# A change to a kernel

A Trainium2 kernel in raw Bass. Each change is traced through the code before it is run; then its result is given, and at the end why.

## The inputs

From the reference program:

~~~python
D_MODEL = 1024
BATCH = 1
SEQ = 512
DEPTH = 2
DEC_BATCH = 8
DEC_SEQ = 1
PAST_LEN = 2048
PAGE_SIZE = 128
N_MIXERS = 2
N_MLA_LAYERS = (DEPTH + 1) // 2
N_POOL_LAYERS = DEPTH // 2
EPS = 1e-6
N_HEADS = 8
QK_NOPE_DIM = 128
QK_ROPE_DIM = 64
V_HEAD_DIM = 128
Q_LORA_RANK = 384
KV_LORA_RANK = 256
CACHE_ROW = KV_LORA_RANK + QK_ROPE_DIM
ROPE_THETA = 10000.0
ATTN_SCALE = (QK_NOPE_DIM + QK_ROPE_DIM) ** -0.5
Q_BLOCK = 128
POOL_WINDOWS = (2, 4, 8, 16)
POOL_GROUPS = len(POOL_WINDOWS)
POOL_GROUP_DIM = D_MODEL // POOL_GROUPS
POOL_STATE_LEN = max(POOL_WINDOWS) - 1
PEER_HEADS = 8
PEER_N_KEYS = 128
PEER_N_EXPERTS = PEER_N_KEYS * PEER_N_KEYS
PEER_TOPK = 16
PEER_QUERY_DIM = 256
PEER_HALF = PEER_QUERY_DIM // 2
PEER_BLOCK = 128
PAGE_POOL_NUM = 5
PAGE_POOL_DEN = 4
kernel_name = 'hybrid_mla_pool_peer_adaln_step'
~~~

The reference program's inputs, by name, type and shape:

~~~text
x_prompt: float32 [1, 512, 1024]
x_sample: float32 [8, 1, 1024]
c_prompt: float32 [1, 1024]
c_sample: float32 [8, 1024]
cache_mla: float32 [1, 160, 128, 320]
state_pool: float32 [1, 8, 15, 1024]
page_table: int32 [8, 16]
norm_mix: float32 [2, 1024]
norm_ffn: float32 [2, 1024]
w_ada: float32 [2, 1024, 6144]
b_ada: float32 [2, 6144]
w_mla_in: float32 [1, 1024, 704]
g_q_lat: float32 [1, 384]
g_kv_lat: float32 [1, 256]
w_uq: float32 [1, 384, 1536]
w_uk: float32 [1, 256, 8, 128]
w_uv: float32 [1, 256, 8, 128]
g_qn_nope: float32 [1, 128]
g_qn_rope: float32 [1, 64]
g_kn_nope: float32 [1, 128]
g_kn_rope: float32 [1, 64]
w_mla_out: float32 [1, 1024, 1024]
w_pool: float32 [1, 4, 256, 256]
pool_scale: float32 [1, 1024]
w_peer_q: float32 [2, 1024, 2048]
peer_subkeys: float32 [2, 8, 2, 128, 128]
peer_u: float32 [2, 16384, 1024]
peer_v: float32 [2, 16384, 1024]
~~~

## The kernel

This version passes the check below. Parts that the changes do not touch are left out, as marked.

~~~python
from contextlib import ExitStack
import numpy as np
import concourse.bass as bass
from concourse import mybir
F32 = mybir.dt.float32
U32 = mybir.dt.uint32
I32 = mybir.dt.int32
ALU = mybir.AluOpType
ACT = mybir.ActivationFunctionType
AX_X = mybir.AxisListType.X
P = 128
D = 1024
DC = D // P
SEQ = 512
NT = SEQ // P
NS = 8
NC = NS + 1
PAST = 2048
PAGE = 128
NPG = PAST // PAGE
DEPTH = 2
EPS = 1e-6
NH = 8
NOPE, ROPE, VD = 128, 64, 128
QH = NOPE + ROPE
QL, KL = 384, 256
QLC, KLC = QL // P, KL // P
ROW = KL + ROPE
ZW = QL + KL + ROPE
SCALE = float(QH) ** -0.5
# ... lines 31 to 33 left out
PH = 8
NK = 128
TOPK = 16
PEER_HALF = 128
# ... lines 38 to 40 left out
LOWEST = -3.0e38
GRP = 2
# ... lines 43 to 45 left out
WK = DC * 2 * NK + 2 * NK
# ... lines 47 to 79 left out
def decoder_step(nc, T, O):
    ctx = ExitStack()
    with ctx:
# ... lines 83 to 85 left out
        def sem(name):
            if name not in sems:
                sems[name] = ctx.enter_context(nc.semaphore(name))
            return sems[name]
        ada_rows = nc.dram_tensor("ada_rows", (DEPTH, NC, ADA), F32, kind="Internal").ap()
        W = 12240
        x_tok = sb("x_tok", [P, NT + 1, D])
        big = sb("big", [P, 16384])
        ring = sb("ring", [P, 8, D])
        mod_mix = sb("mod_mix", [P, 3, D])
# ... lines 96 to 100 left out
        tiny = sb("tiny", [P, 64])
        newton = sb("newton", [P, 48])
        ones = sb("ones", [P, P])
        ident = small[:, 0:P]
# ... lines 105 to 120 left out
        w_ukT_at = pos[0]
# ... lines 122 to 157 left out
        probs = [hT[:, 0:SEQ], hT[:, SEQ:2 * SEQ], work[:, latT_at:latT_at + SEQ]]
        score_bank = lambda h: pb[(0, 1, 3)[h % 3]]
        PGRP = 4
        keep = sb("keep", [P, 256])
        own_dram = nc.dram_tensor("own_scores", (NS, NH), F32, kind="Internal").ap()
# ... lines 163 to 166 left out
        s_own = keep[0:1, 192:256]
        pos[0] = 0
        mod_ffn = region(work, 3 * D, W).rearrange("p (m n) -> p m n", m=3)
# ... lines 170 to 175 left out
        cached_own = region(work, KL, W)
        mod_row = cached_all[:, 0:3 * D].rearrange("p (m n) -> p m n", m=3)
# ... lines 178 to 199 left out
        kss = region(big, NPG * NH, 16384)
        krn = region(big, NPG * NH, 16384)
        krt = region(big, NPG * NH, 16384)
        sc_s = region(big, (NPG + 1) * NH, 16384).rearrange("p (g h) -> p g h", g=NPG + 1)
        ps_s = region(big, (NPG + 1) * NH, 16384).rearrange("p (g h) -> p g h", g=NPG + 1)
        ctx_s = region(big, KLC * NH * NS, 16384).rearrange("p (c h s) -> p c h s", c=KLC, h=NH)
# ... lines 206 to 210 left out
        ctx_n = [rot[:, :, :].rearrange("p a b -> p (a b)"), causal]
# ... lines 212 to 220 left out
        cand = region(big, 2 * NK, 16384)
        hits = region(big, 2 * NK, 16384)
        cachedT = region(big, 3 * P, 16384)
        assert pos[0] <= w_uk_at
# ... lines 225 to 231 stand in the diff
        w_out_late = [wk[(i + 1) % 2][:, 0:2 * D].rearrange("p (h n) -> p h n", h=2) for i in range(4)]
        ring_flat = ring[:, :, :].rearrange("p a n -> p (a n)")
        slot += [ring_flat[:, i * 2 * D:(i + 1) * 2 * D] for i in range(4)]
        hid_rep = mod_smp[:, 0:2, :]
        slot += [mod_mix[:, 0:2, :].rearrange("p a n -> p (a n)")]
        hid = [hbuf[:, 0, :], hbuf[:, 1, :], hbuf[:, 2, :], mod_mix[:, 2, :]]
        hid_s, hid_8 = hid[0], hid[1]
        state, pool_gain_s = hid[2], h_keep
        dT = hT
        pb = [ctx.enter_context(nc.psum_tensor(f"bank{i}", [P, 512], F32)) for i in range(8)]
        tokens = lambda t: P if t < NT else NS
        S0, S1 = 2 * NT, 2 * NT + 1
        order = [0, 1, 2, 3, 4, 5, 6, S0, 7, S1]
        TILE_TURNS, SMP_TURNS = KK // GRP, TOPK // GRP // 2
        opens = {}
        at_turn = []
        for i_, n_ in enumerate(order):
# ... lines 249 to 263 stand in the diff
        for q_ in range(NT):
            for h_ in range(PH):
                for at_, (a_, part_) in zip(PART_AT[q_], PARTS):
                    ranks[head_turn(q_, h_) + at_] = (2 * q_ + a_, h_, part_)
        smp_open = {S0: opens[6], S1: opens[7] + 12}
        for n_ in (S0, S1):
            for part_ in range(4):
# ... lines 271 to 277 stand in the diff
        busy = set(range(41, 46))
        for n_ in range(1, S0):
            busy |= set(range(opens[n_] - 2, opens[n_] + 1))
# ... lines 281 to 305 left out
        class Turns:
            def __init__(self, eng, own):
                self.eng, self.own, self.n, self.given = eng, own, {}, {}
            def next(self, name, unit=1, times=1):
                self.n[name] = self.n.get(name, 0) + unit * times
                self.eng.wait_ge(sem(name), self.n[name])
            def done(self, ins, name=None):
                name = name or self.own
                self.given[name] = self.given.get(name, 0) + 1
                ins.then_inc(sem(name), 1)
                self.eng.wait_ge(sem(name), self.given[name])
            def mark(self, ins, name):
                self.given[name] = self.given.get(name, 0) + 1
                ins.then_inc(sem(name), 1)
                return self.given[name]
        for name in ("first_in", "first_set", "value_ps", "value_out", "value_ready", "own_used", "o_ready0", "o_ready1", "x_in", "consts_in", "c_in", "ada_used", "ada_row", "ada_out0", "ada_out1", "table_in", "mix_w_in0", "mix_w_in1", "mix_w_in2", "mix_w_in3", "mix_w_in4", "out_w_in", "gains_in", "rot_in",
                     "mods_in", "pool_in", "state_in", "rows_out", "own_out", "own_in",
                     "y_out", "state_out", "dve_step", "act_step", "slot_turn", "gain_s_in", "pool_gain_in", "smp_mods_in", "link_done", "wait_done", "rank_step", "smp_step", "gate_in", "smp_gate_in", "wk_in0", "wk_in1", "pst_out", "mix_w_free", "smp_w_in0", "smp_w_in1"):
# ... lines 324 to 326 left out
        def _(sp):
# ... lines 328 to 384 left out
            for i, t in enumerate(mla_order):
# ... lines 386 to 391 left out
                if i == 2:
                    w.next("own_ready")
                    ld(own_dram, tiny[0:NS, 40:48], "own_out")
                    sp.wait_ge(sem("qkT_ps"), 2)
                    sp.wait_ge(sem("ada_used"), UNITS * NSLICE)
                    ada_stored(UNITS)
                    ld(w_out, T["w_mla_out"][0].rearrange("(c p) n -> p c n", p=P), "out_w_in")
                if i == NT:
                    sp.wait_ge(sem("hT_ps"), NT + 1)
                    for m, k in ((0, 1), (1, 0)):
                        ld(mod_first[:, m, :], ada_rows[0, NC - 1, (3 + k) * D:(4 + k) * D].partition_broadcast(P), "first_in")
            def load_head(l, i, h):
                ld(wk[i % 2], T["wk"][l, h], f"wk_in{i % 2}")
# ... lines 405 to 411 stand in the diff
                    page = sp.value_load(pages[0:1, r * NPG + g:r * NPG + g + 1], min_val=0, max_val=T["cache_mla"].shape[1] - 1)
                    ld(cached[g], T["cache_mla"][0, bass.ds(page, 1)].rearrange("a p n -> (a p) n"), f"page_in{g // PGRP}")
                ld(cached_own[0:1, :], O["rows_s"][0, r:r + 1, 0, 0:KL], f"page_in{NPG // PGRP}")
# ... lines 415 to 421 left out
            def turn(t):
                for q in range(NT):
                    for h in range(PH):
                        i = q * PH + h
                        if h >= 2 and t == head_turn(q, h - 2) - 2:
                            sp.wait_ge(sem("sco_ps"), i - 1)
                            load_head(q // 2, i, h)
                        if q and h < 2 and t == (40, opens[2] + 8, opens[4] + 8)[q - 1] + h:
                            sp.wait_ge(sem("sco_ps"), q * PH)
                            if q >= 2:
                                sp.wait_ge(sem("mix_w_free"), q - 1)
                            load_head(q // 2, i, h)
                for n in (S0, S1):
                    for h in range(PH):
                        i = NT * PH + (n - S0) * PH + h
                        if t == smp_open[n] + 2 + 3 * h:
                            if h >= 2:
                                sp.wait_ge(sem("smp_sco_ps"), (n - S0) * PH + h - 1)
                            elif n == S0:
                                sp.wait_ge(sem("smp_out_ps"), 5)
                            else:
                                sp.wait_ge(sem("mix_w_free"), 3)
                            load_head(layer_of(n), i, h)
                for r in range(1, NS):
# ... lines 446 to 451 stand in the diff
                    mods(mod_ffn, 0, 3, "prompt", P, T["norm_ffn"][0], gain)
                    sp.wait_ge(sem("rows_out"), 16 * (NT + 1))
                    sp.wait_ge(sem("own_out"), 16)
                    ld(s_own, own_dram.rearrange("(a s) h -> a (s h)", a=1), "own_in")
# ... lines 456 to 459 left out
                if t == 47:
                    sp.wait_ge(sem("hT2_ps"), NT)
# ... lines 462 to 467 left out
                for n in mix_at:
                    if t == mix_at[n] - 2:
                        sp.wait_ge(sem("choice_set"), n // 2 * 2 * PH)
# ... lines 471 to 474 left out
                if t == out_turn - 2:
                    sp.wait_ge(sem("sco_ps"), NT * PH)
                    sp.wait_ge(sem("ctx_ps"), NS)
                    ld(w_uv_late, T["w_uv"][0].rearrange("(c p) h d -> p c (h d)", p=P), "smp_w_in0")
                    ld(mod_row[0:NS, 2, :], ada_rows[0, 0:NS, 2 * D:3 * D], "smp_gate_in")
                for i in range(4):
                    if t == out_turn - 2 + 2 * i:
                        if i:
                            sp.wait_ge(sem("smp_out_ps"), i)
                        ld(w_out_late[i], T["w_mla_out"][0, 2 * i * VD:2 * (i + 1) * VD].rearrange("(h p) n -> p h n", p=P), f"smp_w_in{(i + 1) % 2}")
                for n in mix_at:
                    if t == mix_at[n] - 2:
                        sp.wait_ge(sem("sco_ps"), n // 2 * PH)
                        pooling_weights()
                if t == mix_at[6] + 1:
                    sp.wait_ge(sem("x_routed"), NT)
                    ld(mod_ffn[:, 2, :], ada_rows[1, NC - 1, 5 * D:6 * D].partition_broadcast(P), "gate_in")
                if t == mix_at[6] + 4:
                    sp.wait_ge(sem("h_mix"), 4)
                    ld(O["pst_p"][0, 0], hid[3][P - STATE:P, :], "pst_out")
                if t == smp_open[S0] - 2:
                    sp.wait_ge(sem("smp_added"), 1)
# ... lines 497 to 523 left out
        def _(pe):
# ... lines 525 to 583 left out
                    pe.wait_ge(sem("qkT_ready"), i if i > 2 else 1)
# ... lines 585 to 612 left out
                        pe.wait_ge(sem("x_mixed"), t - 1)
# ... lines 614 to 618 left out
            def turn_heads(i):
                t = mla_order[i]
                q3 = qs.rearrange("p (h d) -> p h d", h=NH)
                w.next("qk_norm")
                if i == 1:
                    pe.wait_ge(sem("z_ready"), 3)
                    pe.wait_ge(sem("value_out"), 1)
                for h in range(NH):
                    pe.transpose(pb[(4 if i == 1 else 6) + h // 4][:, h % 4 * P:(h % 4 + 1) * P], q3[:, h, 0:NOPE], ident)
                    pe.transpose(pb[h // 4][0:ROPE, h % 4 * P:(h % 4 + 1) * P], q3[:, h, NOPE:QH], ident)
                    last = pe.transpose(pb[2 + h // 4][:, h % 4 * P:(h % 4 + 1) * P], ks[:, h * NOPE:(h + 1) * NOPE], ident)
                last.then_inc(sem("qkT_ps"), 1)
                ada_point()
# ... lines 632 to 640 left out
                last.then_inc(sem("qkT_ps"), 1)
                pe.wait_ge(sem("qkT_ready"), 2)
# ... lines 643 to 648 left out
            def attend(t):
                keys = (t + 1) * P
                pe.wait_ge(sem("qkT_ready"), t + 1 if t == 0 else t + 2)
# ... lines 652 to 655 left out
                def scores(h):
                    bank = score_bank(h)
                    mm(bank[:, 0:keys], qnT[:, h * P:(h + 1) * P], knT[:, h, 0:keys], start=True, stop=False)
                    mm(bank[:, t * P:keys], ident, causal, start=False, stop=False)
                    mm(bank[:, 0:keys], qrT[0:ROPE, h * P:(h + 1) * P], krT[0:ROPE, 0:keys], start=False, stop=True)\
                        .then_inc(sem("s_ps"), 1)
# ... lines 662 to 666 left out
                def head_out(h):
                    w.next("pT_ready")
                    if h == 0:
# ... lines 670 to 672 left out
                        if t:
                            pe.wait_ge(sem("x_mixed"), t)
# ... lines 675 to 677 left out
                    if h % 4 == 3:
                        last.then_inc(sem("o_ps"), 1)
# ... lines 680 to 685 left out
            def mix_out(t, b):
                if t == 0 and b == 0:
                    w.next("out_w_in", 16)
                for h in range(NH):
                    if h % 4 == 0 and b == 0:
                        pe.wait_ge(sem(f"o_ready{h // 4}"), t + 1)
                    last = mm(pb[4 + b][:, :], oT[:, h * P:(h + 1) * P], w_out[:, h, b * 512:(b + 1) * 512],
                              start=(h == 0), stop=(h == NH - 1))
                if b:
                    last.then_inc(sem("mix_ps"), 1)
# ... lines 696 to 699 left out
            latents(2)
            turn_heads(1)
# ... lines 702 to 713 stand in the diff
                    latents(t + 4)
            def turn_page(r, g):
                t = page_at[r, g] - 1
                no = r * NPG + g
# ... lines 718 to 723 left out
                pe.transpose(pb[7][0:ROPE, 2 * P:3 * P], cached[g][:, KL:ROW], ident).then_inc(sem("page_ps"), 1)
            def project_page(r, g):
                no = r * NPG + g
                pe.wait_ge(sem("pageT"), no + 1)
                if g == 0 and r:
                    pe.wait_ge(sem("ctx_ready"), r)
                at = g * 16
# ... lines 731 to 745 left out
            def spread_max(r):
                pe.wait_ge(sem("s_max"), r + 1)
                pe.transpose(pb[6][0:NH, 0:P], tiny[:, 8:8 + NH], ident).then_inc(sem("max_ps"), 1)
            def spread_max2(r):
                pe.wait_ge(sem("max_diag"), r + 1)
                mm(pb[6][:, P:P + NH], ones[0:NH, :], tiny[0:NH, 16:16 + NH], start=True, stop=True).then_inc(sem("maxb_ps"), 1)
            def context(r):
                pe.wait_ge(sem("p_sum"), r + 1)
                mm(pb[6][0:NH, 144:145], tiny[:, 24:24 + NH], ones[:, 0:1], start=True, stop=True)
                pe.wait_ge(sem(f"page_in{NPG // PGRP}"), 16 * (r + 1))
                for g in range(NPG + 1):
                    last = mm(pb[6][0:NH, 160:160 + KL], ps_s[:, g, :], cached[g][:, 0:KL] if g < NPG else cached_own, start=(g == 0), stop=(g == NPG))
                last.then_inc(sem("ctx_ps"), 1)
            def context_cols(r):
                pe.wait_ge(sem("ctx_norm"), r + 1)
# ... lines 761 to 763 left out
                last.then_inc(sem("ctx_cols"), 1)
            def sample_heads():
                pe.wait_ge(sem("ctx_ready"), NS)
# ... lines 767 to 771 left out
                last.then_inc(sem("smp_out_ps"), 1)
# ... lines 773 to 775 left out
                    pe.wait_ge(sem("k_squares1"), NS * NPG)
# ... lines 777 to 781 left out
                last.then_inc(sem("smp_out_ps"), 1)
# ... lines 783 to 786 left out
                    pe.wait_ge(sem("k_squares1"), pages_till(mix_at[n] + 3))
# ... lines 788 to 825 left out
                        pe.wait_ge(sem("k_squares1"), pages_till(norm_turn[n] + 1))
# ... lines 827 to 849 left out
                    pe.wait_ge(sem("sco_ready"), i)
# ... lines 851 to 856 left out
                last.then_inc(sem("sco_ps"), 1)
# ... lines 858 to 889 left out
                    pe.wait_ge(sem("k_squares1"), pages_till(opens[n] - 2))
# ... lines 891 to 900 left out
                pe.wait_ge(sem("sco_ready"), scores_till(rank_turn[n, h] + 1))
# ... lines 902 to 965 left out
            def expert_turn(t):
# ... lines 967 to 978 left out
                        if half:
                            last.then_inc(sem("v_used"), 1)
# ... lines 981 to 989 stand in the diff
                    expert_turn(t)
        @block.scalar
        def _(act):
# ... lines 993 to 1029 left out
            def keep_value(t):
                if t in value_early:
                    act.activation(values[t].rearrange("p (h d) -> p h d", h=NH), value_early[t], ACT.Copy).then_inc(sem("value_ready"), 1)
# ... lines 1033 to 1060 left out
            def turn_heads(i):
                t = mla_order[i]
                w.next("qkT_ps")
                for b in range(2):
                    copy(qnT[:, b * 512:(b + 1) * 512], pb[(4 if i == 1 else 6) + b][:, :])
                    copy(qrT[0:ROPE, b * 512:(b + 1) * 512], pb[b][0:ROPE, :])
                    copy(knT[:, 4 * b:4 * b + 4, t * P:(t + 1) * P], pb[2 + b][:, :].rearrange("p (h n) -> p h n", h=4),
                         "qkT_ready" if b else None)
                ada_point()
# ... lines 1070 to 1080 left out
            def attend(t):
                keys = (t + 1) * P
                def soften(h):
                    w.next("s_neg")
                    w.done(act.activation(probs[h % 3][:, 0:keys], score_bank(h)[:, 0:keys], ACT.Exp, bias=tiny[:, 56 + h % 2:57 + h % 2],
                                          accum_out=tiny[:, 58 + h % 2:59 + h % 2]), "p_ready")
                def heads_out(half):
                    w.next("o_ps")
                    copy(oT[:, half * 512:(half + 1) * 512], pb[4 + half][:, :], f"o_ready{half}")
                if t == 0:
                    act.wait_ge(sem("ada_out0"), 16 * 4 * UNITS // 2)
                soften(0)
                soften(1)
                for h in range(NH):
                    w.next("pT_ps")
                    copy(pT[h % 2][:, 0:keys], pb[2 + h % 2 * 4][:, 0:keys], "pT_ready")
                    if h + 2 < NH:
                        soften(h + 2)
                    if h == 5:
                        heads_out(0)
                heads_out(1)
# ... lines 1102 to 1104 left out
            project(1)
            latents(2)
            turn_heads(1)
# ... lines 1108 to 1117 stand in the diff
                    latents(t + 4)
            def copy_page(r, g):
                act.wait_ge(sem("page_ps"), r * NPG + g + 1)
                act.activation(cachedT[:, 0:256], pb[7][:, 0:256], ACT.Copy)
                act.activation(cachedT[0:ROPE, 256:384], pb[7][0:ROPE, 256:384], ACT.Copy).then_inc(sem("pageT"), 1)
            def square_page(r, g, half):
                act.wait_ge(sem(f"kk_ps{half}"), r * NPG + g + 1)
                for h in range(4):
                    k = pb[2 + half][:, h * NOPE:(h + 1) * NOPE]
                    at = g * NH + half * 4 + h
                    last = act.activation(k, k, ACT.Square, accum_out=kss[:, at:at + 1])
                last.then_inc(sem(f"k_squares{half}"), 1)
            def exp_scores(r):
                act.wait_ge(sem("s_shift"), r + 1)
                act.activation(ps_s[:, :, :], sc_s[:, :, :], ACT.Exp).then_inc(sem("ps_ready"), 1)
            def copy_sample_heads():
                act.wait_ge(sem("smp_out_ps"), 1)
# ... lines 1135 to 1147 left out
            def copy_spread(n):
                act.wait_ge(sem("spread_ps"), 2 * n + 1)
                if n:
                    act.wait_ge(sem("dots_set"), GRP * opens[n])
# ... lines 1152 to 1167 left out
                    act.wait_ge(sem("sco_ps"), i)
# ... lines 1169 to 1171 left out
                act.wait_ge(sem("sco_ps"), i + 1)
                if i >= 2:
                    act.wait_ge(sem("sides_done"), 2 * (i - 2) + 2)
                act.activation(sco[i % 2], pb[1][:, :], ACT.Copy).then_inc(sem("sco_ready"), 1)
# ... lines 1176 to 1248 left out
            def scale_turn(t):
# ... lines 1250 to 1253 left out
                for j in range(GRP):
                    if t >= 2:
                        act.wait_ge(sem("v_used"), (t - 2) * GRP + j + 1)
# ... lines 1257 to 1262 stand in the diff
                if t >= 0:
                    scale_turn(t)
                late_background(t)
        @block.gpsimd
        def _(pool):
            nc.gpsimd.memset(ones[:, :], 1.0).then_inc(sem("ones_set"), 1)
            for u in range(UNITS):
                l, k = divmod(u, 4)
                pool.wait_ge(sem("ada_row"), u + 1)
                pool.sem_inc(sem("slot_turn"), 1)
# ... lines 1273 to 1280 stand in the diff
                i, n, k = at_turn[t]
                if k % (TOPK // GRP) == 0:
                    pool.wait_ge(sem("expert_set"), rank_no(n, k // (TOPK // GRP)) + 1)
                    pool.sem_inc(sem("slot_turn"), 1)
# ... lines 1285 to 1290 stand in the diff
                    pool.indirect_dma_start(slot[g % SLOTS], None, T["uv"].rearrange("l e d -> (l e) d"),
                                            bass.IndirectOffsetOnAxis(index[:, k * GRP + j:k * GRP + j + 1], 0))\
                        .then_inc(sem(f"uv_in{g % SLOTS}"), 16)
        @block.vector
        def _(dve):
            w = Turns(dve, "dve_step")
            d = w.done
            tt, ts, stt = dve.tensor_tensor, dve.tensor_scalar, dve.scalar_tensor_tensor
# ... lines 1299 to 1304 left out
            def inverse_root(y, v, t, link):
                link(ts(y.bitcast(I32), v.bitcast(I32), -0.5, float(0x5F3759DF), ALU.mult, ALU.add))
                for _ in range(3):
                    link(tt(t, y, y, ALU.mult))
                    link(stt(t, t, -0.5, v, ALU.mult, ALU.mult))
                    link(stt(y, t, 1.5, y, ALU.add, ALU.mult))
# ... lines 1311 to 1313 left out
            def norm(xt, hb, m, n):
                d(stt(hb[0:n, :], xt[0:n, :], 1.0, xt[0:n, :], ALU.mult, ALU.mult, accum_out=tiny[0:n, 0:1]))
                d(ts(tiny[0:n, 1:2], tiny[0:n, 0:1], 1.0 / D, EPS, ALU.mult, ALU.add))
                inverse_root(tiny[0:n, 2:3], tiny[0:n, 1:2], newton[0:n, 0:1], d)
                d(stt(hb[0:n, :], xt[0:n, :], tiny[0:n, 2:3], m[0:n, 0, :], ALU.mult, ALU.mult))
                d(tt(hb[0:n, :], hb[0:n, :], m[0:n, 1, :], ALU.add), "h_ready")
# ... lines 1320 to 1324 left out
            gqn, gqr, gkn = (gain_all[:, ZW:ZW + NOPE], gain_all[:, ZW + NOPE:ZW + QH], gain_all[:, ZW + QH:ZW + QH + NOPE])
# ... lines 1326 to 1329 left out
            def latents_norm(i):
                t = mla_order[i]
                if i >= 2:
                    dve.wait_ge(sem("zT_ps"), i)
                    dve.sem_inc(sem("link_done"), 1)
                norm(x_tok[:, t, :], h_of(t), mod_mix if t < NT else mod_smp, tokens(t))
            def rows_norm(i):
                t = mla_order[i]
                n, zt, rt = tokens(t), z_of(t), rot_of(t)
                w.next("z_ready")
                for k, (a, b) in enumerate(((0, QL), (QL, QL + KL), (QL + KL, ZW))):
                    d(stt(sq[0:n, a:b], zt[0:n, a:b], 1.0, zt[0:n, a:b], ALU.mult, ALU.mult, accum_out=tiny[0:n, 4 + k:5 + k]))
                    d(ts(newton[0:n, 24 + k:25 + k], tiny[0:n, 4 + k:5 + k], 1.0 / (b - a), EPS, ALU.mult, ALU.add))
                inverse_root(tiny[0:n, 4:7], newton[0:n, 24:27], newton[0:n, 0:3], d)
                d(stt(zt[0:n, 0:QL], zt[0:n, 0:QL], tiny[0:n, 4:5], gq[0:n], ALU.mult, ALU.mult))
                d(stt(rows[0:n, t, 0:KL], zt[0:n, QL:QL + KL], tiny[0:n, 5:6], gkv[0:n], ALU.mult, ALU.mult))
                d(stt(zt[0:n, QL + KL:ZW], zt[0:n, QL + KL:ZW], tiny[0:n, 6:7], gkr[0:n], ALU.mult, ALU.mult))
                for k in range(2):
                    d(tt(sq[0:n, k * ROPE:(k + 1) * ROPE], zt[0:n, QL + KL:ZW], rt[0:n, k, :], ALU.mult))
                d(rotate(rows[0:n, t, KL:KL + ROPE // 2], rows[0:n, t, KL + ROPE // 2:ROW], sq[0:n, 0:ROPE], sq[0:n, ROPE:2 * ROPE]), "row_ready")
            def heads_norm(i, part):
                t = mla_order[i]
                n, qt, kt, rt = tokens(t), qs_of(t), ks_of(t), rot_of(t)
                q3 = qt[0:n, :].rearrange("p (h d) -> p h d", h=NH)
                s3 = sq[0:n, :].rearrange("p (h d) -> p h d", h=NH)
                k3 = kt[0:n, :].rearrange("p (h d) -> p h d", h=NH)
                def heads(a, width):
                    return tiny[0:n, a:a + 8].unsqueeze(2).to_broadcast([n, NH, width])
                def over_heads(g, width):
                    return g[0:n, :].unsqueeze(1).to_broadcast([n, NH, width])
                if part == 0:
                    dve.wait_ge(sem("qk_ready"), i + 1)
                    dve.sem_inc(sem("link_done"), 1)
                    d(tt(sq[0:n, :], qt[0:n, :], qt[0:n, :], ALU.mult))
                    d(dve.tensor_reduce(tiny[0:n, 8:16], s3[:, :, 0:NOPE], AX_X, ALU.add))
                elif part == 1:
                    d(dve.tensor_reduce(tiny[0:n, 16:24], s3[:, :, NOPE:QH], AX_X, ALU.add))
                    d(tt(sq[0:n, 0:D], kt[0:n, :], kt[0:n, :], ALU.mult))
                    d(dve.tensor_reduce(tiny[0:n, 24:32], sq[0:n, 0:D].rearrange("p (h d) -> p h d", h=NH), AX_X, ALU.add))
                elif part == 2:
                    for a, width in ((8, NOPE), (16, ROPE), (24, NOPE)):
                        d(ts(newton[0:n, a + 16:a + 24], tiny[0:n, a:a + 8], 1.0 / width, EPS, ALU.mult, ALU.add))
                    inverse_root(tiny[0:n, 8:32], newton[0:n, 24:48], newton[0:n, 0:24], d)
                elif part == 3:
                    d(tt(q3[:, :, 0:NOPE], q3[:, :, 0:NOPE], heads(8, NOPE), ALU.mult))
                    d(tt(q3[:, :, 0:NOPE], q3[:, :, 0:NOPE], over_heads(gqn, NOPE), ALU.mult))
                elif part == 4:
                    d(tt(q3[:, :, NOPE:QH], q3[:, :, NOPE:QH], heads(16, ROPE), ALU.mult))
                    d(tt(q3[:, :, NOPE:QH], q3[:, :, NOPE:QH], over_heads(gqr, ROPE), ALU.mult))
                    m = [sq[0:n, k * 512:(k + 1) * 512].rearrange("p (h d) -> p h d", h=NH) for k in range(2)]
                    for k in range(2):
                        d(tt(m[k], q3[:, :, NOPE:QH], rt[0:n, k, :].unsqueeze(1).to_broadcast([n, NH, ROPE]), ALU.mult))
                    d(rotate(q3[:, :, NOPE:NOPE + 32], q3[:, :, NOPE + 32:QH], m[0], m[1]))
                else:
                    d(tt(k3, k3, heads(24, NOPE), ALU.mult), "qk_norm")
            def own_scores():
                n = NS
                q3 = qs_s[0:n, :].rearrange("p (h d) -> p h d", h=NH)
                k3 = ks_s[0:n, :].rearrange("p (h d) -> p h d", h=NH)
                d(tt(sq[0:n, 0:D].rearrange("p (h d) -> p h d", h=NH), q3[:, :, 0:NOPE], k3, ALU.mult))
                d(dve.tensor_reduce(tiny[0:n, 32:40], sq[0:n, 0:D].rearrange("p (h d) -> p h d", h=NH), AX_X, ALU.add))
                d(tt(sq[0:n, 0:512].rearrange("p (h d) -> p h d", h=NH), q3[:, :, NOPE:QH],
# ... lines 1392 to 1513 stand in the diff
                scores = sco[(n // 2 * PH + h) % 2] if n < S0 else sco[0]
                def step(ins):
                    return w.mark(ins, "rank_step")
                def need(at, plain=False):
                    dve.wait_ge(sem("rank_step"), at)
                    if plain:
                        dve.sem_inc(sem("link_done"), 1)
                def e(ins):
                    need(step(ins))
                def told(ins, name):
                    ins.then_inc(sem(name), 1)
# ... lines 1525 to 1547 left out
                if part == 0:
                    if n >= S0:
                        dve.wait_ge(sem("smp_sco_ready"), n - S0 + 1)
                    else:
                        dve.wait_ge(sem("sco_ready"), n // 2 * PH + h + 1)
                    dve.sem_inc(sem("link_done"), 1)
# ... lines 1554 to 1558 left out
                elif part == 2:
                    e(tt(cand[0:m, :].rearrange("p (i j) -> p i j", i=TOPK), vals[0:m, 0:TOPK].unsqueeze(2).to_broadcast([m, TOPK, TOPK]),
                         vals[0:m, TOPK:2 * TOPK].unsqueeze(1).to_broadcast([m, TOPK, TOPK]), ALU.add))
                    dve.sem_inc(sem("link_done"), 1)
# ... lines 1563 to 1566 left out
                else:
# ... lines 1568 to 1585 left out
                    e_dst, g_dst = chosen[0:m, n % 2, 0, :], chosen[0:m, n % 2, 1, :]
                    need(first + 6)
                    e(tt(e_dst, e_side[0:m, 0:TOPK], e_side[0:m, TOPK:2 * TOPK], ALU.add))
# ... lines 1589 to 1594 stand in the diff
                if n >= S0:
                    ts(expert_s, pb[1][:, 0:TOPK // 2], 1.0, None, ALU.mult)
                    ts(gate_s, pb[1][:, TOPK // 2:TOPK], 1.0, None, ALU.mult).then_inc(sem("expert_set"), 1)
                    dve.wait_ge(sem("expert_set"), no + 1)
                    return
                both = pb[1][:, 0:2 * TOPK].rearrange("p (g k s) -> p k g s", g=2, k=2)
                cols = slice(h * TOPK, (h + 1) * TOPK)
                ts(expert[n % NT][:, cols].rearrange("p (s g) -> p g s", g=2), both[:, 0], 1.0, None, ALU.mult)
                ts(gate[n % NT][:, cols].rearrange("p (s g) -> p g s", g=2), both[:, 1], 1.0, None, ALU.mult).then_inc(sem("expert_set"), 1)
# ... lines 1604 to 1611 left out
            def mixer_hidden(n):
# ... lines 1613 to 1615 left out
                dve.sem_inc(sem("h_mix"), 1)
            def mixed(n):
                w.next("map_ps")
                add_rows(tile_of(n), (mod_row if n >= S0 else mod_pool)[:, 2, :], "x_pooled", pb[0:2])
            def background(t):
# ... lines 1621 to 1631 stand in the diff
                for n in mix_at:
                    if t == mix_at[n] + 1:
# ... lines 1634 to 1684 left out
            def expert_dots(t):
# ... lines 1686 to 1692 left out
                    dve.sem_inc(sem("link_done"), 1)
                if n >= S0 and at_turn[t][2] == 0:
                    dve.wait_ge(sem("rep_ready"), n - S0 + 1)
                    dve.sem_inc(sem("link_done"), 1)
                for j in range(GRP):
# ... lines 1698 to 1700 left out
                    at = t % 2 * GRP + j
# ... lines 1702 to 1724 left out
def kernel(**inputs):
# ... lines 1726 to 1733 left out
    keys = np.transpose(inputs["peer_subkeys"], (0, 1, 4, 2, 3)).reshape(DEPTH, PH, PEER_HALF, 2 * NK)
# ... lines 1735 to 1746 left out
~~~

## The check

Each version is built for the chip and then run in the instruction-level simulator with its race detector on. The run must end, and the outputs must be finite and agree with the reference within bounds. A version can fail by a data race, a semaphore race, a deadlock, NaN or inf, wrong values, a read of memory that it has not written, or a refusal by the build. The simulator fills memory that was never written with NaN and refuses most reads of bytes that still belong to an earlier tile.

## Change 1, to the kernel above

~~~diff
--- before.py
+++ after.py
@@ -225,7 +225,7 @@
         slot = [big[:, w_uk_at + (i + 1) * 2 * D:w_uk_at + (i + 2) * 2 * D] for i in range(2)] + [work_slot]
         w_uv_late = wk[0][:, 0:KLC * NH * VD].rearrange("p (c n) -> p c n", c=KLC)
         mod_first = mod_mix[:, 0:2, :]
-        values = [big[:, o:o + D] for o in (w_ukT_at, w_ukT_at + D, DC * ZW + 2 * D, DC * ZW + 3 * D)]
+        values = [big[:, o:o + D] for o in (w_ukT_at, w_ukT_at + D, WK, WK + D)]
         value_early = {0: knT[:, :, 3 * P:4 * P], 1: knT[:, :, 2 * P:3 * P], 2: knT[:, :, 3 * P:4 * P]}
         value_bank = lambda t: (pb[4], pb[5]) if t < 2 else (pb[7], pb[5])
         gain_first = big[:, 2 * WK:2 * WK + D]
@@ -249,15 +249,15 @@
             opens[n_] = len(at_turn)
             at_turn += [(i_, n_, k_) for k_ in range(TILE_TURNS if n_ < S0 else SMP_TURNS)]
         TURNS = len(at_turn)
-        FIRST = -25
-        LAST_OUT = -14
+        FIRST = -35
+        AHEAD = -21
         ADA_PLAN = (0, 2, 2, 2, 3, 3, 3, 3, 3, 3, 3, 3, 3, 3, 3, 3, 4, 4, 4)
         ranked_rows = lambda n: P if n < S0 else SROWS
         outs_of = lambda n: P if n < S0 else NS
         layer_of = lambda n: (n // NT) if n < S0 else n - S0
         tile_of = lambda n: n % NT if n < S0 else NT
         def head_turn(q, h):
-            return (8 * h - 12, 54 + 9 * h, opens[2] + 19 + 12 * h, opens[4] + 19 + 12 * h)[q]
+            return (8 * h - 12 if h else -20, 54 + 9 * h, opens[2] + 19 + 12 * h, opens[4] + 19 + 12 * h)[q]
         PART_AT = ((0, 1, 2, 3, 4, 5, 6, 7), (0, 1, 2, 3, 4, 5, 7, 8), (0, 1, 2, 5, 6, 7, 10, 11), (0, 1, 2, 5, 6, 7, 10, 11))
         PARTS = ((0, 0), (0, 1), (0, 2), (1, 0), (1, 1), (1, 2), (0, 3), (1, 3))
         ranks = {}
@@ -271,7 +271,7 @@
                 ranks[smp_open[n_] + 34 + part_] = (n_, 0, part_)
         def rank_no(n, h):
             return n // 2 * 16 + h * 2 + n % 2 if n < S0 else 64 + n - S0
-        norm_turn = {0: -24, 1: -23, 2: 40, 3: 41, 4: opens[2] + 8, 5: opens[2] + 10, 6: opens[4] + 8, 7: opens[4] + 10,
+        norm_turn = {0: -34, 1: -33, 2: 40, 3: 41, 4: opens[2] + 8, 5: opens[2] + 10, 6: opens[4] + 8, 7: opens[4] + 10,
                      S0: smp_open[S0] + 2, S1: smp_open[S1] + 2}
         mix_at = {4: opens[2], 6: opens[4]}
         ybank = lambda i: pb[4:6]
@@ -405,7 +405,6 @@
             sp.wait_ge(sem("z_ps"), NT + 1)
             ld(gain_first, T["norm_ffn"][0].partition_broadcast(P), "first_in")
             load_head(0, 0, 0)
-            load_head(0, 1, 1)
             sp.wait_ge(sem("first_set"), 1)
             def load_pages(r):
                 for g in range(NPG):
@@ -446,6 +445,9 @@
                     if t == tail[r - 1] + 4:
                         sp.wait_ge(sem("ctx_ps"), r)
                         load_pages(r)
+                if t == AHEAD:
+                    sp.wait_ge(sem("o_ps"), 2 * NT)
+                    load_head(0, 1, 1)
                 if t == -5:
                     sp.wait_ge(sem("x_mixed"), NT)
                     ld(pages, T["page_table"].rearrange("(a s) g -> a (s g)", a=1), "table_in")
@@ -702,12 +704,11 @@
             project(2)
             sample_absorb()
             latents(3)
-            for t in range(NT):
+            for t in range(NT - 1):
                 attend(t)
-                if t < NT - 1:
-                    mix_out(t, 0)
-                    turn_heads(t + 2)
-                    mix_out(t, 1)
+                mix_out(t, 0)
+                turn_heads(t + 2)
+                mix_out(t, 1)
                 if t < NT - 2:
                     project(t + 3)
                 if t < NT - 3:
@@ -981,9 +982,12 @@
                 if k == last_k:
                     pe.wait_ge(sem("v_used"), (t + 1) * GRP)
                     pe.sem_inc(sem("y_ps"), 1)
+            pe.wait_ge(sem("qkT_ready"), NT + 1)
             for t in range(FIRST, TURNS):
-                if t == LAST_OUT:
+                if t == AHEAD:
+                    attend(NT - 1)
                     mix_out(NT - 1, 0)
+                if t == -11:
                     mix_out(NT - 1, 1)
                 background(t)
                 if t >= 0:
@@ -1108,10 +1112,9 @@
             project(2)
             sample_absorb()
             latents(3)
-            for t in range(NT):
+            for t in range(NT - 1):
                 attend(t)
-                if t < NT - 1:
-                    turn_heads(t + 2)
+                turn_heads(t + 2)
                 if t < NT - 2:
                     project(t + 3)
                 if t < NT - 3:
@@ -1257,6 +1260,8 @@
                     at = t % 2 * GRP + j
                     act.activation(diag[:, t % 2, j, 0:o], scale_rows, ACT.Copy, scale=wts[:, at:at + 1]).then_inc(sem("diag_set"), 1)
             for t in range(FIRST, TURNS):
+                if t == AHEAD:
+                    attend(NT - 1)
                 if t >= 0:
                     gelu_turn(t)
                 background(t)
@@ -1273,8 +1278,6 @@
                 for g in range(4):
                     at = k * UNIT + g * UGRP
                     pool.dma_start(ada_rows[l, :, at:at + UGRP], ada_stage[u % 2][g * UROWS:g * UROWS + NC, :]).then_inc(sem(f"ada_out{u % 2}"), 16)
-            pool.wait_ge(sem("mix_ps"), NT)
-            pool.sem_inc(sem("slot_turn"), 1)
             pool.wait_ge(sem("rows_out"), 16 * (NT + 1))
             pool.sem_inc(sem("slot_turn"), 1)
             for t in range(TURNS):
@@ -1285,6 +1288,9 @@
                 index = expert[n % NT] if n < S0 else expert_s
                 for j in range(GRP):
                     g = t * GRP + j
+                    if g == 3:
+                        pool.wait_ge(sem("mix_ps"), NT)
+                        pool.sem_inc(sem("slot_turn"), 1)
                     if g >= SLOTS:
                         pool.wait_ge(sem("v_used"), g - SLOTS + 1)
                         pool.sem_inc(sem("slot_turn"), 1)
@@ -1392,122 +1398,7 @@
                      rows[0:n, NT, KL:ROW].unsqueeze(1).to_broadcast([n, NH, ROPE]), ALU.mult))
                 d(dve.tensor_reduce(tiny[0:n, 40:48], sq[0:n, 0:512].rearrange("p (h d) -> p h d", h=NH), AX_X, ALU.add))
                 d(tt(tiny[0:n, 40:48], tiny[0:n, 40:48], tiny[0:n, 32:40], ALU.add), "own_ready")
-            def attend(t):
-                keys = (t + 1) * P
-                def row_max(h):
-                    w.next("s_ps")
-                    b = score_bank(h)
-                    d(dve.tensor_reduce(tiny[:, 60:61], b[:, 0:keys], AX_X, ALU.max))
-                    d(ts(tiny[:, 56 + h % 2:57 + h % 2], tiny[:, 60:61], -1.0, None, ALU.mult), "s_neg")
-                row_max(0)
-                row_max(1)
-                for h in range(NH):
-                    w.next("p_ready")
-                    d(dve.reciprocal(tiny[:, 61:62], tiny[:, 58 + h % 2:59 + h % 2]))
-                    d(ts(probs[h % 3][:, 0:keys], probs[h % 3][:, 0:keys], tiny[:, 61:62], None, ALU.mult), "p_norm")
-                    if h + 2 < NH:
-                        row_max(h + 2)
-                    if t < NT - 1:
-                        if h < 6:
-                            heads_norm(t + 2, h)
-                    elif h == 1:
-                        w.next("first_in", 16, 3)
-                        d(stt(mod_first[:, 0, :], mod_first[:, 0, :], 1.0, gain_first, ALU.add, ALU.mult), "first_set")
-                    elif h in (2, 4):
-                        hidden(h // 2 - 1)
-            def hidden(n):
-                m = outs_of(n)
-                norm(x_tok[0:m, tile_of(n), :], hid[n % 4] if n < S0 else hid_s,
-                     mod_first if n < 2 else mod_ffn if n < S0 else mod_row, m)
-            def add_rows(t, gate_, name, banks):
-                n = tokens(t)
-                for b, bank in enumerate(banks):
-                    part = slice(b * 512, (b + 1) * 512)
-                    d(tt(bank[0:n, :], bank[0:n, :], gate_[0:n, part], ALU.mult))
-                    d(tt(x_tok[0:n, t, part], x_tok[0:n, t, part], bank[0:n, :], ALU.add), name if b else None)
-            def add_mixed(t):
-                dve.wait_ge(sem("mix_ps"), t + 1)
-                dve.sem_inc(sem("link_done"), 1)
-                add_rows(t, mod_mix[:, 2, :], "x_mixed", pb[4:6])
-            latents_norm(0)
-            latents_norm(1)
-            w.next("gains_in", 16, 6)
-            d(stt(gqn, gqn, SCALE, gkn, ALU.mult, ALU.mult))
-            d(ts(gqr, gqr, SCALE, None, ALU.mult))
-            w.next("rot_in", 16, 2)
-            rows_norm(0)
-            rows_norm(1)
-            latents_norm(2)
-            for part in range(6):
-                heads_norm(1, part)
-            rows_norm(2)
-            for part in range(6):
-                heads_norm(0, part)
-            own_scores()
-            latents_norm(3)
-            for t in range(NT):
-                attend(t)
-                if t < NT - 2:
-                    rows_norm(t + 3)
-                if t < NT - 1:
-                    add_mixed(t)
-                if t < NT - 3:
-                    latents_norm(t + 4)
-            d(dve.memset(sc_s[:, :, :], LOWEST))
-            d(dve.memset(cached_own, 0.0), "smp_clear")
-            LINKS = 14
-            def chain(r, start):
-                at = [start]
-                def e(ins, name=None):
-                    if name is None:
-                        at[0] += 1
-                        ins.then_inc(sem("smp_step"), 1)
-                        dve.wait_ge(sem("smp_step"), r * LINKS + at[0])
-                    else:
-                        ins.then_inc(sem(name), 1)
-                        dve.wait_ge(sem(name), r + 1)
-                return e, at
-            def final_scores(r):
-                dve.wait_ge(sem("k_squares1"), r * NPG + NPG)
-                if r == 0:
-                    w.next("own_in", 16)
-                e, at = chain(r, 0)
-                e(ts(kss[:, :], kss[:, :], 1.0 / NOPE, EPS, ALU.mult, ALU.add))
-                inverse_root(krn[:, :], kss[:, :], krt[:, :], e)
-                both = pb[6][:, 0:256].rearrange("p (g a h) -> p g a h", g=NPG, a=2)
-                e(tt(sc_s[:, 0:NPG, :], both[:, :, 0, :], krn[:, :].rearrange("p (g h) -> p g h", g=NPG), ALU.mult))
-                e(tt(sc_s[:, 0:NPG, :], sc_s[:, 0:NPG, :], both[:, :, 1, :], ALU.add))
-                e(ts(sc_s[0:1, NPG, :], s_own[:, r * NH:(r + 1) * NH], 1.0, None, ALU.mult))
-                e(dve.tensor_reduce(tiny[:, 8:8 + NH], sc_s[:, :, :].rearrange("p g h -> p h g"), AX_X, ALU.max), "s_max")
-                assert at[0] == LINKS
-            def top(r):
-                dve.wait_ge(sem("max_ps"), r + 1)
-                dve.tensor_reduce(tiny[0:NH, 34:35], pb[6][0:NH, 0:P], AX_X, ALU.max).then_inc(sem("smp_tail"), 1)
-                dve.wait_ge(sem("smp_tail"), r * 2 + 1)
-                ts(tiny[0:NH, 16:24], ident[0:NH, 0:NH], tiny[0:NH, 34:35], None, ALU.mult).then_inc(sem("max_diag"), 1)
-            def shift(r):
-                dve.wait_ge(sem("maxb_ps"), r + 1)
-                tt(sc_s[:, :, :], sc_s[:, :, :], pb[6][:, P:P + NH].unsqueeze(1).to_broadcast([P, NPG + 1, NH]), ALU.subtract)\
-                    .then_inc(sem("s_shift"), 1)
-            def sums(r):
-                dve.wait_ge(sem("ps_ready"), r + 1)
-                dve.tensor_reduce(tiny[:, 24:24 + NH], ps_s[:, :, :].rearrange("p g h -> p h g"), AX_X, ALU.add).then_inc(sem("p_sum"), 1)
-            def contexts(r):
-                dve.wait_ge(sem("ctx_ps"), r + 1)
-                dve.reciprocal(tiny[0:NH, 32:33], pb[6][0:NH, 144:145]).then_inc(sem("smp_tail"), 1)
-                dve.wait_ge(sem("smp_tail"), r * 2 + 2)
-                for c in range(KLC):
-                    last = ts(ctx_n[c][0:NH, :], pb[6][0:NH, 160 + c * P:160 + (c + 1) * P], tiny[0:NH, 32:33], None, ALU.mult)
-                last.then_inc(sem("ctx_norm"), 1)
-            def keep_context(r):
-                dve.wait_ge(sem("ctx_cols"), r + 1)
-                ts(ctx_s[:, :, :, r:r + 1].rearrange("p c h s -> p c (h s)"), pb[6][:, 432:432 + 2 * NH].rearrange("p (c h) -> p c h", c=KLC),
-                   1.0, None, ALU.mult).then_inc(sem("ctx_ready"), 1)
-            def add_sample():
-                dve.wait_ge(sem("smp_out_ps"), 5)
-                w.next("smp_gate_in", 16)
-                add_rows(NT, mod_row[:, 2, :], "smp_added", pb[2:4])
-            def rank(n, h, part, between):
+            def rank(n, h, part, between=lambda: None):
                 l, m, no = layer_of(n), ranked_rows(n), rank_no(n, h)
                 a = n % 2 if n < S0 else 0
                 idxf, best, flat, soft_n = idxf2[n % 2], best2[n % 2], flat2[n % 2], soft_n2[n % 2]
@@ -1589,6 +1480,125 @@
                     dve.wait_ge(sem("soft_ready"), no + 1)
                     e(dve.reciprocal(soft_n[0:m, 2:3], soft_n[0:m, 1:2]))
                     told(ts(g_dst, best[0:m, :], soft_n[0:m, 2:3], None, ALU.mult), "choice_set")
+            def attend(t):
+                keys = (t + 1) * P
+                def row_max(h):
+                    w.next("s_ps")
+                    b = score_bank(h)
+                    d(dve.tensor_reduce(tiny[:, 60:61], b[:, 0:keys], AX_X, ALU.max))
+                    d(ts(tiny[:, 56 + h % 2:57 + h % 2], tiny[:, 60:61], -1.0, None, ALU.mult), "s_neg")
+                row_max(0)
+                row_max(1)
+                for h in range(NH):
+                    w.next("p_ready")
+                    d(dve.reciprocal(tiny[:, 61:62], tiny[:, 58 + h % 2:59 + h % 2]))
+                    d(ts(probs[h % 3][:, 0:keys], probs[h % 3][:, 0:keys], tiny[:, 61:62], None, ALU.mult), "p_norm")
+                    if h + 2 < NH:
+                        row_max(h + 2)
+                    if h < 6:
+                        if t < NT - 1:
+                            heads_norm(t + 2, h)
+                        else:
+                            rank(*ranks[h - 20])
+            def hidden(n):
+                m = outs_of(n)
+                norm(x_tok[0:m, tile_of(n), :], hid[n % 4] if n < S0 else hid_s,
+                     mod_first if n < 2 else mod_ffn if n < S0 else mod_row, m)
+            def add_rows(t, gate_, name, banks):
+                n = tokens(t)
+                for b, bank in enumerate(banks):
+                    part = slice(b * 512, (b + 1) * 512)
+                    d(tt(bank[0:n, :], bank[0:n, :], gate_[0:n, part], ALU.mult))
+                    d(tt(x_tok[0:n, t, part], x_tok[0:n, t, part], bank[0:n, :], ALU.add), name if b else None)
+            def add_mixed(t):
+                dve.wait_ge(sem("mix_ps"), t + 1)
+                dve.sem_inc(sem("link_done"), 1)
+                add_rows(t, mod_mix[:, 2, :], "x_mixed", pb[4:6])
+            latents_norm(0)
+            latents_norm(1)
+            w.next("gains_in", 16, 6)
+            d(stt(gqn, gqn, SCALE, gkn, ALU.mult, ALU.mult))
+            d(ts(gqr, gqr, SCALE, None, ALU.mult))
+            w.next("rot_in", 16, 2)
+            rows_norm(0)
+            rows_norm(1)
+            latents_norm(2)
+            for part in range(6):
+                heads_norm(1, part)
+            rows_norm(2)
+            for part in range(6):
+                heads_norm(0, part)
+            own_scores()
+            latents_norm(3)
+            for t in range(NT):
+                attend(t)
+                if t < NT - 2:
+                    rows_norm(t + 3)
+                if t == NT - 2:
+                    w.next("first_in", 16, 3)
+                    d(stt(mod_first[:, 0, :], mod_first[:, 0, :], 1.0, gain_first, ALU.add, ALU.mult), "first_set")
+                    hidden(0)
+                    dve.wait_ge(sem("qkT_ps"), NT + 1)
+                    dve.sem_inc(sem("link_done"), 1)
+                    hidden(1)
+                if t < NT - 1:
+                    add_mixed(t)
+                if t < NT - 3:
+                    latents_norm(t + 4)
+            d(dve.memset(sc_s[:, :, :], LOWEST))
+            d(dve.memset(cached_own, 0.0), "smp_clear")
+            LINKS = 14
+            def chain(r, start):
+                at = [start]
+                def e(ins, name=None):
+                    if name is None:
+                        at[0] += 1
+                        ins.then_inc(sem("smp_step"), 1)
+                        dve.wait_ge(sem("smp_step"), r * LINKS + at[0])
+                    else:
+                        ins.then_inc(sem(name), 1)
+                        dve.wait_ge(sem(name), r + 1)
+                return e, at
+            def final_scores(r):
+                dve.wait_ge(sem("k_squares1"), r * NPG + NPG)
+                if r == 0:
+                    w.next("own_in", 16)
+                e, at = chain(r, 0)
+                e(ts(kss[:, :], kss[:, :], 1.0 / NOPE, EPS, ALU.mult, ALU.add))
+                inverse_root(krn[:, :], kss[:, :], krt[:, :], e)
+                both = pb[6][:, 0:256].rearrange("p (g a h) -> p g a h", g=NPG, a=2)
+                e(tt(sc_s[:, 0:NPG, :], both[:, :, 0, :], krn[:, :].rearrange("p (g h) -> p g h", g=NPG), ALU.mult))
+                e(tt(sc_s[:, 0:NPG, :], sc_s[:, 0:NPG, :], both[:, :, 1, :], ALU.add))
+                e(ts(sc_s[0:1, NPG, :], s_own[:, r * NH:(r + 1) * NH], 1.0, None, ALU.mult))
+                e(dve.tensor_reduce(tiny[:, 8:8 + NH], sc_s[:, :, :].rearrange("p g h -> p h g"), AX_X, ALU.max), "s_max")
+                assert at[0] == LINKS
+            def top(r):
+                dve.wait_ge(sem("max_ps"), r + 1)
+                dve.tensor_reduce(tiny[0:NH, 34:35], pb[6][0:NH, 0:P], AX_X, ALU.max).then_inc(sem("smp_tail"), 1)
+                dve.wait_ge(sem("smp_tail"), r * 2 + 1)
+                ts(tiny[0:NH, 16:24], ident[0:NH, 0:NH], tiny[0:NH, 34:35], None, ALU.mult).then_inc(sem("max_diag"), 1)
+            def shift(r):
+                dve.wait_ge(sem("maxb_ps"), r + 1)
+                tt(sc_s[:, :, :], sc_s[:, :, :], pb[6][:, P:P + NH].unsqueeze(1).to_broadcast([P, NPG + 1, NH]), ALU.subtract)\
+                    .then_inc(sem("s_shift"), 1)
+            def sums(r):
+                dve.wait_ge(sem("ps_ready"), r + 1)
+                dve.tensor_reduce(tiny[:, 24:24 + NH], ps_s[:, :, :].rearrange("p g h -> p h g"), AX_X, ALU.add).then_inc(sem("p_sum"), 1)
+            def contexts(r):
+                dve.wait_ge(sem("ctx_ps"), r + 1)
+                dve.reciprocal(tiny[0:NH, 32:33], pb[6][0:NH, 144:145]).then_inc(sem("smp_tail"), 1)
+                dve.wait_ge(sem("smp_tail"), r * 2 + 2)
+                for c in range(KLC):
+                    last = ts(ctx_n[c][0:NH, :], pb[6][0:NH, 160 + c * P:160 + (c + 1) * P], tiny[0:NH, 32:33], None, ALU.mult)
+                last.then_inc(sem("ctx_norm"), 1)
+            def keep_context(r):
+                dve.wait_ge(sem("ctx_cols"), r + 1)
+                ts(ctx_s[:, :, :, r:r + 1].rearrange("p c h s -> p c (h s)"), pb[6][:, 432:432 + 2 * NH].rearrange("p (c h) -> p c h", c=KLC),
+                   1.0, None, ALU.mult).then_inc(sem("ctx_ready"), 1)
+            def add_sample():
+                dve.wait_ge(sem("smp_out_ps"), 5)
+                w.next("smp_gate_in", 16)
+                add_rows(NT, mod_row[:, 2, :], "smp_added", pb[2:4])
             def place_choice(n, h):
                 no = rank_no(n, h)
                 dve.wait_ge(sem("choice_ps"), no + 1)
@@ -1621,11 +1631,11 @@
                 def weights():
                     if t >= 0:
                         expert_weights(t)
-                if t in ranks:
+                if t in ranks and t > -15:
                     rank(*ranks[t], weights)
                 else:
                     weights()
-                if t == -4:
+                if t == -11:
                     add_mixed(NT - 1)
                 if t == 1:
                     set_mods(mod_ffn, P, gain)
~~~

### Trace

1. The hunks in order.
 - `values[2]`, `values[3]` move from `DC*ZW+2D`, `+3D` to `WK`, `WK+D` in `big`.
 - `FIRST` becomes -35. `AHEAD = -21` replaces `LAST_OUT`. `head_turn(0,0)` goes from -12 to -20, and `norm_turn` 0 and 1 go to -34 and -33.
 - SP: `load_head(0,1,1)` moves to turn `AHEAD`, behind `o_ps` 2*NT.
 - PE and ACT: `attend(NT-1)` moves into the turn loop at -21. `mix_out(3,0)` follows it on PE, and `mix_out(3,1)` is at -11. PE waits for `qkT_ready` NT+1 before the loop.
 - Pool: the `mix_ps` wait moves to g == 3.
 - DVE: `rank` is defined earlier. `attend(3)` calls `ranks[-20..-15]`. `first_set`, `hidden(0)` and `hidden(1)` move to t == 2. `background` runs ranks only for t > -15. `add_mixed(3)` moves to -11.

2. New value slots. WK = 8\*2\*128 + 2\*128 = 2304, so the two values occupy big[2304:4352]. `gain_first` is big[4608:5632], so there is no overlap. The first DC\*ZW = 8\*704 = 5632 columns appear to be the latent weights, finished once `latents(4)` has run at t = 0. Tile 3's value comes from `project(4)` at t = 1, later on PE. If `wk[1]` is big[WK:2WK], it overlaps the values. The delayed load covers that: `o_ps` rises twice per tile, and 8 means every value read is done.

3. Does SP deadlock? At -22 it waits `sco_ps` >= 1 for head 2, and at -21 it waits `o_ps` 8. Both come from PE work that needs only head 0's weights, loaded before the loop. No cycle appears there.

4. DVE at t = 2. `w.next("first_in", 16, 3)` needs 48. SP issues two loads after `hT_ps` 5 (`latents(4)`, at t = 0) and one after `z_ps` 5. None needs a DVE step later than t = 2. `hidden(0)` and `hidden(1)` read tiles 0 and 1, mixed at t = 0 and t = 1. The `qkT_ps` 5 wait is met by `turn_heads(4)`, whose `qk_norm` comes from `heads_norm(4,5)` inside `attend(2)`. That closes.

5. Ranks. Head 0 takes turns -20 to -13 by `PART_AT[0]`. h = 0..5 gives keys -20..-15, and the parts are (0,0),(0,1),(0,2),(1,0),(1,1),(1,2). Turns -14 and -13, both part 3, remain for `background`. Head 1 starts at 8-12 = -4. No part is lost or run twice.

6. Pool. Could g = 0, 1 or 2 overwrite a value still being read? They wait for `expert_set` 1. Its DVE writer follows `choice_ps`, which PE issues after `attend(3)`. The Trainium skill's TensorE page states that matmuls start and complete in program order, so the value reads are over. The ring slots start at g = 3, behind `mix_ps` NT. Whether `work_slot` meets `oT` is decided by left-out lines.

7. PSUM at the start of the loop. `turn_heads(4)` leaves pb[0..3], pb[6] and pb[7] being copied by ACT. The new `pe.wait_ge(sem("qkT_ready"), NT + 1)` covers those copies, which is the wait that the moved `attend` used to supply. `mix_out(3,0)` writes pb[4] only after `o_ready0` and `o_ready1` reach 4, so the head outputs there have been copied.

8. Where must head 0's PEER scores be? DVE in `attend(3)`, h = 0, runs `p_norm`, then `row_max(2)`, then `rank(*ranks[-20])`, whose part 0 executes `dve.wait_ge(sem("sco_ready"), ... + 1)`, that is 1. ACT supplies it with `act.activation(sco[i % 2], pb[1][:, :], ACT.Copy).then_inc(sem("sco_ready"), 1)` after `sco_ps` 1. While DVE is blocked there, PE and ACT cannot pass head 1, since the next `p_norm` never arrives. So both the score matmul and its copy must precede `attend(3)` in the PE and ACT streams, in a turn <= -22. Otherwise the kernel deadlocks. The exact turn is in left-out lines. SP's `sco_ps` wait at `head_turn - 2` = -22 and the choice of AHEAD = -21 fit the earlier placement.

9. With that placement, who protects pb[1]? Head 0's PEER scores lie in pb[1] until ACT's copy finishes. PE then enters `attend(3)`. `score_bank(1)` is `pb[(0,1,3)[1]]` = pb[1], and `scores(1)` writes `bank[:, 0:512]` with `start=True`, the whole bank. The visible wait is `pe.wait_ge(sem("qkT_ready"), t + 2)` = 5. It was already met before the loop by copies older than the PEER scores, so it says nothing about the `sco` copy.

10. Does another edge carry ACT's copy to PE? The visible PE waits on `sco_ready` are two. One is `pe.wait_ge(sem("sco_ready"), i)` ahead of each head's scores, which is 0 for head 0 and reaches 1 only at head 1. Head 1's weights load after `o_ps` 8, so that comes after `attend(3)`. The other is tied to `rank_turn[n, h] + 1`, with head 0's last rank parts at -14 and -13. `p_norm`, `p_ready` and `pT_ready` come after `scores(0)` and `scores(1)`; DVE's `row_max(1)` itself waits for `s_ps`. DVE waits for `sco_ready` 1 only after its third `row_max`, too late for `scores(1)`. In the version before, `attend(3)` preceded all PEER scores, so this pairing on pb[1] is new.

11. Consequence. PE may overwrite pb[1] while ACT is still reading it. The PSUM page of the Trainium skill says a TensorE write and a ScalarE read of one bank and quadrant at once is a collision that the hardware does not arbitrate. Lines 652 to 655 and 662 to 666 inside PE's `attend` are left out, but that body is unchanged and in the earlier order had no PEER scores to wait for.

12. Remaining places. `mix_out(3,1)` at -11 precedes `add_mixed(3)` at DVE's -11, which waits `mix_ps` 4. SP's `x_mixed` NT wait at -5 follows. These cause no stall. The hidden-transpose buffers and their banks are in left-out lines.

13. Weighing. The counts, value slots, loads and Pool order close. What remains is pb[1]: ACT's `sco` copy of head 0 against PE's `scores(1)` of tile 3, with no printed semaphore from the first to the second. The alternative placement would deadlock, but the turn numbers speak against it. The forecast is a data race on PSUM bank 1, with the left-out `attend` lines as the main uncertainty.

Verdict before the run: it fails with a data race (chance of passing: 36 in 100).

### Result

The version failed with a data race.

~~~text
PsumBankConflict: PSUM bank conflict (core 0): Activation READ(bank1) and the earlier PE WRITE(bank1) both use PSUM bank 1, partitions 0-31, and nothing orders them: the earlier instruction is PE instruction #904 and engine Activation is only synchronized with PE instructions through #899.
Prior Instruction I-3365 :  PE Matmult out=[dt.float32@bank1_set+384:[[512, 128], [1, 128]]] in=[dt.float32@small_set+128:[[408, 128], [1, 128]], dt.float32@small_set:[[408, 128], [1, 128]]] start_tensor_calc=False stop_tensor_calc=False tile_size=(128, 128) tile_position=(0, 0) 
Current Instruction I-10749 : ACT Activation wait:S[sco_ps]>=1 out=[dt.float32@big_set+8192:[[16384, 128], [1, 512]]] in=[dt.float32@bank1_set:[[512, 128], [1, 512]], 0, 1, 0] func=ActivationFunctionType.Copy  update:S[sco_ready]++1
~~~

## Trying a fix

Steps 9 to 11 found it. PE #904 is the causal matmul of `scores(1)` in `attend(NT - 1)`; I-10749 is ACT's `sco` copy, ordered only after PE #899. PE must wait for `sco_ready` 1; before `attend` covers all three score banks.

~~~diff
--- before.py
+++ after.py
@@ -986,4 +986,5 @@
             for t in range(FIRST, TURNS):
                 if t == AHEAD:
+                    pe.wait_ge(sem("sco_ready"), 1)
                     attend(NT - 1)
                     mix_out(NT - 1, 0)
~~~

ACT's increment of `sco_ready` follows its read of pb[1], so PE cannot start `scores(1)` before that read ends. No cycle should arise: the copy needs only `sco_ps` 1, and its lack of any order after #904 places it ahead of ACT's `soften(0)`. Later increments come from ACT in order, so the count is safe. A second fault in left-out buffers or banks, which this race hid, remains the main risk. Chance of passing: 75 in 100.

The patched version passed the check.

The run confirms that the wait clears the conflict; the patched version was not run on a chip. The patch cures the fault. Placed before `scores(0)`, it also orders that head, which writes pb[0], after the copy; a wait ahead of `scores(1)` of tile 3 would likely do. That the copy needs only `sco_ps` 1 rested in part on the left-out lines 1169 to 1171; the patched run ended without a deadlock.

## Why change 1 failed

The rule, from the message and the Trainium skill's PSUM page, is that two engines' accesses to one bank and quadrant must be ordered. Before the change `attend(3)` stood ahead of the loop, so before these scores. The results on a chip could be harmed: on overlap the collision raises an error and mostly corrupts the read, and a PE write that lands first replaces the PEER scores (not run).

The trace in hindsight. The forecast was right. Steps 8 to 10 decided it.

Step 7 is false in "writes pb[4] only after `o_ready0` and `o_ready1` reach 4": heads 0 to 3 are written after `o_ready0` alone, which still covers `pb[4]`.

Step 10 is false in "`p_ready` ... come after `scores(0)` and `scores(1)`": the first `p_ready` needs `scores(0)` alone. PE is not shown waiting for it before `scores(1)`.

The result settles that the scores come before `attend(3)`, and that the left-out `attend` lines hold no saving wait. Step 8's exact turn and step 11's view that the `attend` body holds no wait for the PEER scores rested on left-out lines; step 6 left `work_slot` open, and the patched version's pass shows no fault there.

To carry over. When a block is moved past another user of the same PSUM bank on one engine, check that its accesses stay ordered, directly or through a chain of waits, against the other engine's accesses to that bank and quadrant; a wait already met by older copies does not order it.
